# A change to a kernel

A Trainium2 kernel in Tile. Each change is traced through the code before it is run; then its result is given, and at the end why.

## The inputs

From the reference program:

~~~python
D_MODEL = 1024
BATCH = 1
SEQ = 1024
DEPTH = 1
CONV_WIDTH = D_MODEL
CONV_K = 3
HEAD_DIM = 64
N_Q_HEADS = 8
N_KV_HEADS = 2
GQA_GROUP = N_Q_HEADS // N_KV_HEADS
WINDOW = 128
BLOCK = WINDOW
ROPE_THETA = 10000.0
Q_WIDTH = N_Q_HEADS * HEAD_DIM
KV_WIDTH = N_KV_HEADS * HEAD_DIM
D_FF = 2816
FFN_CONV_K = 3
EPS = 1e-5
IN_SIZES = (CONV_WIDTH, CONV_WIDTH, CONV_WIDTH, Q_WIDTH, KV_WIDTH, KV_WIDTH, D_MODEL, D_MODEL)
IN_WIDTH = sum(IN_SIZES)
IN_SPLITS = tuple(int(c) for c in np.cumsum(IN_SIZES)[:-1])
kernel_name = "hybrid_shortconv_swa_sinks_convffn"
_drawn_inputs = setup_inputs
def setup_inputs(seed: int = 0) -> dict:
    key = jax.random.key(seed)
    ks = jax.random.split(key, 20)
    f32 = jnp.float32
    def nrm(k, shape, scale):
        return jax.random.normal(k, shape, f32) * scale
    x = jax.random.normal(ks[0], (BATCH, SEQ, D_MODEL), f32)
    positions = jnp.broadcast_to(jnp.arange(SEQ, dtype=jnp.int32), (BATCH, SEQ))
    return {
        "x": x,
        "positions": positions,
        "norm_mix_w": 1.0 + nrm(ks[1], (DEPTH, D_MODEL), 0.02),
        "w_in": nrm(ks[2], (DEPTH, D_MODEL, IN_WIDTH), D_MODEL ** -0.5),
        "b_in": nrm(ks[3], (DEPTH, IN_WIDTH), 0.02),
        "conv_mix_w": nrm(ks[4], (DEPTH, CONV_K, CONV_WIDTH), CONV_K ** -0.5),
        "w_conv_out": nrm(ks[5], (DEPTH, CONV_WIDTH, D_MODEL), CONV_WIDTH ** -0.5),
        "w_attn_out": nrm(ks[6], (DEPTH, Q_WIDTH, D_MODEL), Q_WIDTH ** -0.5),
        "b_attn_out": nrm(ks[7], (DEPTH, D_MODEL), 0.02),
        "sinks": nrm(ks[8], (DEPTH, N_Q_HEADS), 1.0),
        "w_mix_out": nrm(ks[9], (DEPTH, D_MODEL, D_MODEL), D_MODEL ** -0.5),
        "norm_ffn_w": 1.0 + nrm(ks[10], (DEPTH, D_MODEL), 0.02),
        "w_ffn_up": nrm(ks[11], (DEPTH, D_MODEL, 2 * D_FF), D_MODEL ** -0.5),
        "ffn_conv_w": nrm(ks[12], (DEPTH, FFN_CONV_K, D_FF), FFN_CONV_K ** -0.5),
        "ffn_conv_b": nrm(ks[13], (DEPTH, D_FF), 0.02),
        "w_ffn_down": nrm(ks[14], (DEPTH, D_FF, D_MODEL), D_FF ** -0.5),
        "norm_final_w": 1.0 + nrm(ks[15], (D_MODEL,), 0.02),
    }
def setup_inputs(seed=0):
    import zlib
    import numpy as np
    out = dict(_drawn_inputs(seed))
    spreads = {}
    factors = {'norm_mix_w': 2.783,
     'b_attn_out': 44.096,
     'sinks': 64.0,
     'norm_ffn_w': 12.652,
     'ffn_conv_b': 17.574,
     'norm_final_w': 8.172,
     'b_in': 3.464}
    for name, (base, spread) in spreads.items():
        noise = np.random.default_rng([zlib.crc32(name.encode()), seed]).standard_normal(out[name].shape)
        drawn = base * np.exp(spread * noise) if base else spread * noise
        out[name] = __import__('jax').numpy.asarray(drawn.astype(out[name].dtype))
    for name, factor in factors.items():
        out[name] = (out[name] * factor).astype(out[name].dtype)
    return out
~~~

## The kernel

This version passes the check below.

~~~python
from contextlib import ExitStack
import numpy as np
import concourse.bass as bass
import concourse.tile as tile
from concourse import mybir
from concourse._compat import with_exitstack
F32 = mybir.dt.float32
F32R = mybir.dt.float32r
I32 = mybir.dt.int32
AF = mybir.ActivationFunctionType
ALU = mybir.AluOpType
P = 128
D = 1024
T = 1024
KC = D // P
NT = T // P
DFF = 2816
NF = DFF // P
NG = NF // 2
HD = 64
WIN = 128
EPS = 1e-5
N_ACT = 16
N_TMP = 2
N_WARM = (16, 2, 5)
SCALE = HD ** -0.5
MAGIC = 12582912.0
TWO_PI = 6.283185307179586
NEG = -3.0e38
COL_BIN = 0
COL_CW = COL_BIN + 46
COL_BAO = COL_CW + 24
COL_FW = COL_BAO + 8
COL_FB = COL_FW + 3 * NF
COL_SINK = COL_FB + NF
N_COL = COL_SINK + 8
CST_ID = 0
CST_FREQ = 128
CST_MASK = CST_FREQ + 32
N_CST = CST_MASK + 512
U_Q, U_K, U_V = 0, 4, 5
U_C, U_X, U_B = 6, 14, 22
U_GC, U_GA = 30, 38
def pieces_of_inv_two_pi(n):
    from fractions import Fraction
    rest = 1 / (2 * Fraction(314159265358979323846264338327950288419716939937510, 10 ** 50))
    out = []
    for _ in range(n):
        e = 0
        while rest * Fraction(2) ** e < 2 ** 11:
            e += 1
        k = int(rest * Fraction(2) ** e)
        out.append(float(Fraction(k) / Fraction(2) ** e))
        rest -= Fraction(k) / Fraction(2) ** e
    return out
@with_exitstack
def hybrid_kernel(ctx, tc, x, pos, cst, pcol, norms, w_in, w_ao, w_co, w_mix, w_up, w_down, out):
    nc = tc.nc
    const = ctx.enter_context(tc.tile_pool(name="const", bufs=1))
    small = ctx.enter_context(tc.tile_pool(name="small", bufs=3))
    actp = ctx.enter_context(tc.tile_pool(name="actp", bufs=N_ACT))
    tmpp = ctx.enter_context(tc.tile_pool(name="tmpp", bufs=N_TMP))
    rawp = ctx.enter_context(tc.tile_pool(name="rawp", bufs=2))
    dram = ctx.enter_context(tc.tile_pool(name="dram", bufs=1, space=bass.MemoryType.DRAM))
    psum = tc.alloc_tile_pool(name="psum", bufs=4, space=bass.MemoryType.PSUM)
    midp = tc.alloc_tile_pool(name="midp", bufs=2)
    wp = tc.alloc_tile_pool(name="wp", bufs=3)
    edge = ctx.enter_context(tc.tile_pool(name="edge", bufs=1, side="right"))
    edge.tile([P, 744], F32, name="edge")
    big = tc.alloc_tile_pool(name="big", bufs=1, side="right")
    def act(name, dt=F32, shape=(P, T)):
        return actp.tile(list(shape), dt, name=name, tag="act")
    def tmp(name, dt=F32, shape=(P, T)):
        return tmpp.tile(list(shape), dt, name=name, tag="tmp")
    def mid(name, dt=F32, shape=(P, 4, T)):
        return midp.tile(list(shape), dt, name=name, tag="mid")
    def ps(name, shape=(P, T)):
        return psum.tile(list(shape), F32, name=name, tag="mm")
    cst_sb = const.tile([P, N_CST], F32, name="cst_sb")
    pcol_sb = const.tile([P, N_COL], F32, name="pcol_sb")
    ident = cst_sb[:, CST_ID:CST_ID + P]
    masks = [cst_sb[:, CST_MASK + 256 * i:CST_MASK + 256 * (i + 1)] for i in range(2)]
    eps = const.tile([P, 1], F32, name="eps")
    def pc(i):
        return pcol_sb[:, i:i + 1]
    def norm_weights(i):
        wb = act(f"nw{i}")
        tc.keep_in_program_order(nc.scalar.dma_start(wb, norms[i:i + 1, :].broadcast_to([P, D])))
        return wb
    def load_unit(src, name):
        raw = rawp.tile([P, 1024], F32, name=f"raw_{name}", tag="raw")
        nc.sync.dma_start(raw, src)
        return raw
    def split_unit(raw, name, spare=False, eng=None):
        if spare:
            hi, lo = act(f"wh_{name}", F32R), act(f"wl_{name}", F32R)
        else:
            hl = wp.tile([P, 2, 1024], F32R, name=f"w_{name}", tag="w")
            hi, lo = hl[:, 0], hl[:, 1]
        split(raw, hi, lo, eng)
        return hi, lo
    def unit(src, name, spare=False):
        return split_unit(load_unit(src, name), name, spare)
    def split(src, hi, lo, eng=None):
        first = nc.scalar.copy(hi, src)
        (eng or nc.vector).tensor_sub(lo, src, hi.bitcast(F32))
        return first
    def mm3(dst, ah, al, bh, bl, first, last):
        nc.tensor.matmul(dst, ah, bh, start=first, stop=False)
        nc.tensor.matmul(dst, ah, bl, start=False, stop=False)
        nc.tensor.matmul(dst, al, bh, start=False, stop=last)
    def rstd_of(sums, name):
        st = small.tile([P, 6], F32, name=f"st_{name}", tag="st")
        if len(sums) > 1:
            nc.vector.tensor_add(st[:, 0:1], sums[0], sums[1])
            sums = [st[:, 0:1]]
        nc.scalar.activation(st[:, 2:3], sums[0], AF.Sqrt, bias=eps, scale=1.0 / D)
        nc.vector.tensor_scalar(st[:, 1:2], sums[0], 1.0 / D, EPS, op0=ALU.mult, op1=ALU.add)
        nc.vector.reciprocal(st[:, 3:4], st[:, 2:3])
        nc.vector.scalar_tensor_tensor(st[:, 4:5], st[:, 3:4], st[:, 1:2], st[:, 3:4], op0=ALU.mult, op1=ALU.mult)
        nc.vector.tensor_scalar(st[:, 4:5], st[:, 4:5], -0.5, 1.5, op0=ALU.mult, op1=ALU.add)
        nc.vector.tensor_mul(st[:, 5:6], st[:, 3:4], st[:, 4:5])
        return st[:, 5:6]
    def square_sum(xt, junk, name):
        ss = small.tile([P, 1], F32, name=f"ss_{name}", tag="ss", bufs=4)
        nc.scalar.activation(junk, xt, AF.Square, accum_out=ss)
        return ss
    def norm_rows(xt, wb, name, alloc=act):
        y = alloc(f"y_{name}")
        r = rstd_of([square_sum(xt, y, name)], name)
        nc.vector.scalar_tensor_tensor(y, xt, r, wb, op0=ALU.mult, op1=ALU.mult)
        return y
    turned = {}
    def norm_cols(y, u, t, name, step=None):
        if step is not True:
            tp = turned[name] = ps(f"tp_{name}", (P, KC, P))
            for kc in range(KC):
                nc.tensor.transpose(tp[:, kc], y[:, kc * P:(kc + 1) * P], ident)
        if step is not False:
            cols = slice(t * P, (t + 1) * P)
            split(turned[name], u[:, 0, :, cols], u[:, 1, :, cols])
    def gemm_part(acc, w, u, cols, kcs=range(KC)):
        for kc in kcs:
            f = slice(kc * P, (kc + 1) * P)
            mm3(acc[:, cols], w[0][:, f], w[1][:, f], u[:, 0, kc, cols], u[:, 1, kc, cols], kc == 0, kc == KC - 1)
    halves = [slice(h * 512, (h + 1) * 512) for h in range(2)]
    def gemm_feat(w, u, name):
        acc = ps(f"ps_{name}")
        for cols in halves:
            gemm_part(acc, w, u, cols)
        return acc
    def rope_angles():
        v = nc.vector
        c = pieces_of_inv_two_pi(5)
        rt = mid("rt")
        cost, sint = [rt[:, i].rearrange("p (t a b f) -> p t a b f", t=NT, a=2, b=2) for i in range(2)]
        ang, rr, f, acc, a1, ri = [rt[:, 2 + i // 4, (i % 4) * 256:(i % 4 + 1) * 256].rearrange("p (t f) -> p t f", t=NT) for i in range(6)]
        a1r, ri, a2 = a1.bitcast(F32R), ri.bitcast(I32), ang
        yield v.tensor_copy(posf, posi)
        yield v.tensor_mul(ang, posf.unsqueeze(2).broadcast_to([P, NT, 32]),
                           cst_sb[:, CST_FREQ:CST_FREQ + 32].unsqueeze(1).broadcast_to([P, NT, 32]))
        yield v.tensor_copy(a1r, ang)
        yield v.tensor_sub(ang, ang, a1)
        yield v.tensor_scalar_mul(f, a1, c[0])
        yield v.tensor_copy(ri, f)
        yield v.tensor_copy(rr, ri)
        yield v.tensor_sub(acc, f, rr)
        v = nc.gpsimd
        for a, ci in ((a2, c[0]), (a1, c[1]), (a2, c[1]), (a1, c[2])):
            yield v.tensor_scalar_mul(f, a, ci)
            yield v.tensor_scalar_add(rr, f, MAGIC)
            yield v.tensor_scalar_sub(rr, rr, MAGIC)
            yield v.tensor_sub(f, f, rr)
            yield v.tensor_add(acc, acc, f)
        v = nc.vector
        for a, ci in ((a2, c[2]), (a1, c[3]), (a2, c[3]), (a1, c[4])):
            yield v.scalar_tensor_tensor(acc, a, ci, acc, op0=ALU.mult, op1=ALU.add)
        yield v.tensor_scalar_add(f, acc, MAGIC)
        yield v.tensor_scalar_sub(f, f, MAGIC)
        yield v.tensor_sub(ang, acc, f)
        yield v.tensor_scalar_add(acc, acc, 0.25)
        yield v.tensor_scalar_add(f, acc, MAGIC)
        yield v.tensor_scalar_sub(f, f, MAGIC)
        yield v.tensor_sub(rr, acc, f)
        for i in range(2):
            for dst, src, sign in ((cost, rr, 1), (sint, ang, 2 * i - 1)):
                nc.scalar.activation(dst[:, :, :, i], src.unsqueeze(2).broadcast_to([P, NT, 2, 32]), AF.Sin, scale=sign * TWO_PI)
        tables.extend([cost, sint])
    def turn_on(n=99):
        for _ in zip(range(n), angles):
            pass
    def rope_table(src, name):
        tp = ps(f"tp_{name}", (P, NT, P))
        for t in range(NT):
            nc.tensor.transpose(tp[:, t], src[:, t].rearrange("p a b f -> p (a b f)"), ident)
        dst = act(name)
        nc.scalar.copy(dst, tp.rearrange("p t q -> p (t q)"))
        return dst
    posi = const.tile([P, NT], I32, name="posi")
    warm = const.tile([P, 1], F32, name="warm")
    posf = const.tile([P, NT], F32, name="posf")
    u = big.tile([P, 2, KC, T], F32R, name="u1", tag="u")
    tables = []
    angles = rope_angles()
    xts, ys, early, ps_early = {}, {}, {}, {}
    zero = const.tile([P, 512], mybir.dt.bfloat16, name="zero")
    def keep_warm(n):
        z = ps("warm_up", (P, 512))
        for _ in range(n):
            nc.tensor.matmul(z, zero[:, :P], zero, start=True, stop=True)
    def load_x(t):
        xts[t] = act(f"x_{t}")
        nc.sync.dma_start(xts[t], x[t * P:(t + 1) * P, :])
    def rows_of(t):
        ys[t] = norm_rows(xts[t], wb, f"a{t}")
    def cols_of(t, step=None):
        norm_cols(ys[t], u, t, f"a{t}", step)
    def part(name, qt):
        if qt == 0:
            ps_early[name] = ps(f"ps_{name}")
        cols = slice(qt * 256, (qt + 1) * 256)
        for a, b in ((0, 0), (1, 0), (0, 1)):
            for kc in range(KC):
                f = slice(kc * P, (kc + 1) * P)
                nc.tensor.matmul(ps_early[name][:, cols], early[name][a][:, f], u[:, b, kc, cols],
                                 start=(a + b + kc) == 0, stop=b == 1 and kc == KC - 1)
    with tc.manual_schedule(engines={mybir.EngineType.PE, mybir.EngineType.Activation, mybir.EngineType.DVE, mybir.EngineType.SP, mybir.EngineType.Pool}):
        nc.vector.memset(eps, EPS)
        nc.scalar.activation(warm, eps, AF.Sqrt)
        nc.gpsimd.memset(zero, 0.0)
        keep_warm(N_WARM[0])
        load_x(0)
        nc.scalar.dma_start(posi, pos)
        nc.scalar.dma_start(cst_sb[:, CST_FREQ:CST_MASK], cst[:, CST_FREQ:CST_MASK])
        wb = act("nw0")
        nc.sync.dma_start(wb, norms[0:1, :].broadcast_to([P, D]))
        load_x(1)
        nc.sync.dma_start(cst_sb[:, :CST_FREQ], cst[:, :CST_FREQ])
        raw_k = load_unit(w_in[U_K], "k")
        load_x(2)
        load_x(3)
        raw_q0 = load_unit(w_in[U_Q], "q0")
        load_x(4)
        turn_on(2)
        rows_of(0)
        turn_on(1)
        rows_of(1)
        cols_of(0, False)
        keep_warm(N_WARM[1])
        cols_of(0, True)
        early["k"] = split_unit(raw_k, "k", eng=nc.gpsimd)
        turn_on(5)
        cols_of(1)
        keep_warm(N_WARM[2])
        raw_q1 = load_unit(w_in[U_Q + 1], "q1")
        load_x(5)
        load_x(6)
        load_x(7)
        nc.sync.dma_start(pcol_sb, pcol)
        nc.sync.dma_start(cst_sb[:, CST_MASK:], cst[:, CST_MASK:])
        rows_of(2)
        turn_on(20)
        early["q0"] = split_unit(raw_q0, "q0")
        rows_of(3)
        part("k", 0)
        cols_of(2)
        early["q1"] = split_unit(raw_q1, "q1")
        rows_of(4)
        part("q0", 0)
        cols_of(3)
        rows_of(5)
        part("q1", 0)
        part("k", 1)
        cols_of(4)
        rows_of(6)
        part("q0", 1)
        cols_of(5)
        rows_of(7)
        turn_on(4)
        part("q1", 1)
        part("k", 2)
        cols_of(6)
        turn_on(7)
        part("q0", 2)
        cols_of(7)
        turn_on()
        part("q1", 2)
        part("k", 3)
        table_cos = rope_table(tables[0], "cos")
        w_q2 = unit(w_in[U_Q + 2], "q2")
        part("q0", 3)
        table_sin = rope_table(tables[1], "sin")
        part("q1", 3)
    def rope_load(acc, col, name):
        r, sw = act(f"r_{name}"), act(f"sw_{name}")
        nc.scalar.activation(r, acc, AF.Identity, bias=pc(col))
        for b in range(4):
            o = b ^ 1
            nc.gpsimd.dma_start(sw[b * 32:(b + 1) * 32], r[o * 32:(o + 1) * 32])
        return r, sw, name
    def rope(part):
        r, sw, name = part
        q = tmp(f"q_{name}")
        nc.vector.tensor_mul(q, r, cos)
        nc.vector.tensor_mul(sw, sw, sin)
        nc.vector.tensor_add(q, q, sw)
        return q
    own = [slice(0, HD), slice(HD, P)]
    other = [own[1], own[0]]
    qs = [mid(f"qs{g}", F32R) for g in range(2)]
    ks = [act(f"ks{g}", F32R) for g in range(2)]
    kl = act("kl", F32R)
    def rope_keys(part):
        k = rope(part)
        for g in range(2):
            split(k[own[g]], ks[g][own[g]], kl[own[g]])
        for g in range(2):
            nc.vector.tensor_copy(ks[g][other[g]], ks[g][own[g]].bitcast(F32))
    def rope_queries(part, c):
        q = rope(part)
        for g in range(2):
            split(q[own[g]], qs[g][own[g], c], qs[g][other[g], c])
    turn = {"k": rope_load(ps_early["k"], COL_BIN + U_K, "k")}
    for i in range(2):
        turn[i] = rope_load(ps_early[f"q{i}"], COL_BIN + U_Q + i, f"q{i}")
    cos, sin = table_cos, table_sin
    ps_q2 = gemm_feat(w_q2, u, "q2")
    rope_keys(turn["k"])
    turn[2] = rope_load(ps_q2, COL_BIN + U_Q + 2, "q2")
    for i in range(2):
        rope_queries(turn[i], i)
    turn[3] = rope_load(gemm_feat(unit(w_in[U_Q + 3], "q3"), u, "q3"), COL_BIN + U_Q + 3, "q3")
    for i in range(2, 4):
        rope_queries(turn[i], i)
    pv = gemm_feat(unit(w_in[U_V], "v"), u, "v")
    vraw = act("vraw")
    nc.scalar.activation(vraw, pv, AF.Identity, bias=pc(COL_BIN + U_V))
    steps = [(n, g) for n in range(NT) for g in range(2)]
    fillers = [(U_GA + j, act) for j in range(8)] + [(U_C, tmp), (U_X, None)]
    filled = [None] * len(fillers)
    w_fill, ps_fill = {}, {}
    def fill_split(f, raw):
        w_fill[f] = split_unit(raw, f"fill{f}")
    def fill_part(f, h, kcs):
        if h == 0 and kcs[0] == 0:
            ps_fill[f] = ps(f"ps_fill{f}")
        gemm_part(ps_fill[f], w_fill[f], u, halves[h], kcs)
    def fill_evict(f):
        col, alloc = fillers[f]
        filled[f] = alloc(f"fill{f}")
        return nc.scalar.activation(filled[f], ps_fill[f], AF.Identity, bias=pc(COL_BIN + col))
    class Step:
        def __init__(self, i):
            self.n, self.g = steps[i]
            self.name = f"{self.n}{self.g}"
            self.queries = slice(self.n * P, (self.n + 1) * P)
        def scores(self):
            rows, g = own[self.g], self.g
            w0 = max(0, self.n - 1) * P
            kc = slice(w0, w0 + 256)
            self.s = ps(f"s{self.name}", (P, 4, 256))
            for c in range(4):
                nc.tensor.matmul(self.s[:, c], qs[g][:, c, self.queries], ks[g][:, kc], start=True, stop=False)
                nc.tensor.matmul(self.s[:, c], qs[g][rows, c, self.queries], kl[rows, kc], start=False, stop=True)
        def maxima(self):
            self.p = tmp(f"p{self.name}", F32, (P, 4, 256))
            self.st = st = small.tile([P, 5, 4], F32, name=f"sm{self.name}", tag="sm")
            for c in range(4):
                nc.vector.tensor_tensor_reduce(
                    out=self.p[:, c], in0=self.s[:, c], in1=masks[0 if self.n == 0 else 1], scale=SCALE,
                    scalar=pc(COL_SINK + 4 * self.g + c), op0=ALU.add, op1=ALU.max, accum_out=st[:, 0, c:c + 1])
            nc.vector.tensor_scalar_mul(st[:, 1], st[:, 0], -1.0)
            nc.vector.tensor_add(st[:, 3], st[:, 1], pcol_sb[:, COL_SINK + 4 * self.g:COL_SINK + 4 * self.g + 4])
        def exps(self):
            p, st = self.p, self.st
            for c in range(4):
                nc.scalar.activation(p[:, c], p[:, c], AF.Exp, bias=st[:, 1, c:c + 1], accum_out=st[:, 2, c:c + 1])
            nc.scalar.activation(st[:, 4], st[:, 3], AF.Exp)
        def norms(self):
            p, st = self.p, self.st
            nc.vector.tensor_add(st[:, 2], st[:, 2], st[:, 4])
            nc.vector.reciprocal(st[:, 3], st[:, 2])
            nc.vector.tensor_mul(p, p, st[:, 3].unsqueeze(2).broadcast_to([P, 4, 256]))
        def turn(self):
            self.pt = pt = ps(f"pt{self.name}", (P, 2, 4, P))
            for k2 in range(2):
                for c in range(4):
                    nc.tensor.transpose(pt[:, k2, c], self.p[:, c, k2 * P:(k2 + 1) * P], ident)
        def split(self):
            self.hl = [act(f"p{x}{self.name}", F32R, (P, 2, 4, P)) for x in "hl"]
            split(self.pt, *self.hl)
        def values(self):
            n0 = max(0, self.n - 1)
            self.o = ps(f"o{self.name}", (P, 4, P))
            for i in range(4):
                nc.tensor.matmul(self.o, vs[self.g][:, n0 + i // 2], self.hl[i % 2][:, i // 2], start=i == 0, stop=i == 3)
        def rest(self):
            self.os = act(f"os{self.name}", F32, (P, 4, P))
            r = other[self.g]
            return nc.scalar.copy(self.os[r], self.o[r])
        def total(self):
            r = own[self.g]
            nc.vector.tensor_add(self.os[r], self.o[r], self.os[other[self.g]])
        def store(self):
            r = own[self.g]
            return split(self.os[r], qs[0][r, :, self.queries], qs[1][r, :, self.queries])
    for f in range(2):
        fill_split(f, load_unit(w_in[U_GA + f], f"fill{f}"))
    fill_part(0, 0, range(KC))
    fill_part(0, 1, range(KC))
    tv = ps("tv", (P, NT, P))
    for t in range(NT):
        nc.tensor.transpose(tv[:, t], vraw[:, t * P:(t + 1) * P], ident)
    vs = [act(f"vs{g}", F32R, (P, NT, P)) for g in range(2)]
    for g in range(2):
        split(tv[:, :, own[g]], vs[g][:, :, own[g]], vs[g][:, :, other[g]])
    tc.keep_in_program_order(nc.scalar.activation(warm, eps, AF.Exp))
    raws = {}
    with tc.manual_schedule(engines={mybir.EngineType.PE, mybir.EngineType.Activation, mybir.EngineType.DVE}):
        st = [Step(i) for i in range(len(steps))]
        fill_part(1, 0, range(KC))
        st[0].scores()
        fill_evict(0)
        st[0].maxima()
        fill_part(1, 1, range(KC))
        st[0].exps()
        st[0].norms()
        fill_split(2, load_unit(w_in[U_GA + 2], "fill2"))
        for i, step in enumerate(st):
            nxt = st[i + 1] if i + 1 < len(st) else None
            prev = st[i - 1] if i else None
            f, h = 2 + i // 2, i % 2
            if h == 0 and f + 1 < len(fillers):
                raws[f + 1] = load_unit(w_in[fillers[f + 1][0]], f"fill{f + 1}")
            if nxt:
                nxt.scores()
            if h == 0:
                fill_evict(f - 1)
            if prev:
                prev.rest()
            step.turn()
            if nxt:
                nxt.maxima()
            if prev:
                prev.total()
            step.split()
            if nxt:
                nxt.exps()
            fill_part(f, h, range(KC))
            if nxt is st[-1]:
                nxt.norms()
            if prev:
                prev.store()
            if nxt and nxt is not st[-1]:
                nxt.norms()
            if f + 1 in raws and h == 1:
                fill_split(f + 1, raws[f + 1])
            if i == len(st) - 3:
                raw_ao = [load_unit(w_ao[q], f"ao{q}") for q in range(2)]
            if i == len(st) - 1:
                wa = [split_unit(raw_ao[0], "ao0")]
            step.values()
        st[-1].rest()
        st[-1].total()
        after_attention = st[-1].store().ins
        wa.append(split_unit(raw_ao[1], "ao1"))
    gas = filled[:8]
    def conv_c(i):
        c = tmp(f"c{i}")
        nc.scalar.activation(c, gemm_feat(unit(w_in[U_C + i], f"c{i}"), u, f"c{i}"), AF.Identity, bias=pc(COL_BIN + U_C + i))
        return c
    def conv_x(i, c, px=None):
        if px is None:
            px = gemm_feat(unit(w_in[U_X + i], f"x{i}"), u, f"x{i}")
        nc.vector.scalar_tensor_tensor(c, px, pc(COL_BIN + U_X + i), c, op0=ALU.add, op1=ALU.mult)
        t = tmp(f"cv{i}")
        nc.vector.tensor_scalar_mul(t, c, pc(COL_CW + 2 * 8 + i))
        nc.vector.scalar_tensor_tensor(t[:, 1:], c[:, :-1], pc(COL_CW + 8 + i), t[:, 1:], op0=ALU.mult, op1=ALU.add)
        nc.vector.scalar_tensor_tensor(t[:, 2:], c[:, :-2], pc(COL_CW + i), t[:, 2:], op0=ALU.mult, op1=ALU.add)
        return t
    def conv_b(i, t, z):
        pb = gemm_feat(unit(w_in[U_B + i], f"b{i}"), u, f"b{i}")
        nc.vector.scalar_tensor_tensor(t, pb, pc(COL_BIN + U_B + i), t, op0=ALU.add, op1=ALU.mult)
        split(t, z[:, i % 2, 0], z[:, i % 2, 1])
    t_0 = conv_x(0, filled[8], ps_fill[9])
    ms = gas
    for q in range(4):
        if q > 1:
            wa.append(unit(w_ao[q], f"ao{q}"))
        for jj in range(2):
            j = 2 * q + jj
            with tc.issue_after(after_attention):
                nc.scalar.activation(gas[j], gas[j], AF.Sigmoid)
            ya = ps(f"ya{j}")
            for cols in halves:
                for c in range(4):
                    f = slice((jj * 4 + c) * P, (jj * 4 + c + 1) * P)
                    mm3(ya[:, cols], wa[q][0][:, f], wa[q][1][:, f], qs[0][:, c, cols], qs[1][:, c, cols], c == 0, c == 3)
            nc.vector.scalar_tensor_tensor(ms[j], ya, pc(COL_BAO + j), gas[j], op0=ALU.add, op1=ALU.mult)
    ycs = [None] * 8
    zs = [None] * 4
    def conv_out(gr, hc):
        wc = unit(w_co[gr, hc], f"co{gr}{hc}")
        z = zs[gr]
        for jj in range(4):
            j = 4 * hc + jj
            yp = ps(f"yp{gr}{j}")
            for cols in halves:
                for k2 in range(2):
                    f = slice(k2 * 512 + jj * P, k2 * 512 + (jj + 1) * P)
                    mm3(yp[:, cols], wc[0][:, f], wc[1][:, f], z[:, k2, 0, cols], z[:, k2, 1, cols], k2 == 0, k2 == 1)
            if gr == 0:
                ycs[j] = act(f"yc{j}")
                nc.vector.tensor_copy(ycs[j], yp)
            else:
                nc.vector.tensor_add(ycs[j], yp, ycs[j])
    for gr in range(4):
        z = zs[gr] = mid(f"z{gr}", F32R, (P, 2, 2, T))
        if gr == 0:
            t = t_0
        else:
            c = conv_c(2 * gr)
            conv_out(gr - 1, 0)
            t = conv_x(2 * gr, c)
            conv_out(gr - 1, 1)
        conv_b(2 * gr, t, z)
        c = conv_c(2 * gr + 1)
        t = conv_x(2 * gr + 1, c)
        conv_b(2 * gr + 1, t, z)
    merged = []
    def gate_conv(j):
        gs = tmp(f"gc{j}")
        nc.scalar.activation(gs, gemm_feat(unit(w_in[U_GC + j], f"gc{j}"), u, f"gc{j}"), AF.Sigmoid, bias=pc(COL_BIN + U_GC + j))
        return gs
    def merge(j, gs):
        nc.vector.tensor_mul(gs, gs, ycs[j])
        nc.vector.tensor_add(gs, gs, ms[j])
        hi, lo = act(f"mh{j}", F32R), act(f"ml{j}", F32R)
        split(gs, hi, lo)
        merged.append((hi, lo))
    def token_tile(pairs, wts, t, name):
        yp = ps(f"{name}_{t}")
        tok = slice(t * P, (t + 1) * P)
        for hc in range(2):
            dst = yp[:, hc * 512:(hc + 1) * 512]
            for k, (hi, lo) in enumerate(pairs):
                wh, wl = wts[k // 2][hc]
                f = slice((k % 2) * 512, (k % 2 + 1) * 512)
                mm3(dst, hi[:, tok], lo[:, tok], wh[:, f], wl[:, f], k == 0, k == len(pairs) - 1)
        return yp
    def token_weights(w, gr, name, spare=False):
        return [unit(w[gr, hc], f"{name}{gr}{hc}", spare) for hc in range(2)]
    x1 = [None] * NT
    def add_first(t, yp):
        if t % 4 == 0:
            x1m = mid(f"x1_{t // 4}")
            for i in range(4):
                x1[t + i] = x1m[:, i]
        xr = tmp(f"xr{t}")
        tc.keep_in_program_order(nc.sync.dma_start(xr, x[t * P:(t + 1) * P, :]))
        nc.vector.tensor_add(x1[t], yp, xr)
    def add_next(t, yp):
        nc.vector.tensor_add(x1[t], yp, x1[t])
    def token_group(pairs, w, gr, name, add):
        wts = [token_weights(w, gr, name)]
        for t in range(NT):
            add(t, token_tile(pairs, wts, t, f"{name}p{gr}"))
    gs = gate_conv(0)
    conv_out(3, 0)
    gs1 = gate_conv(1)
    conv_out(3, 1)
    merge(0, gs)
    merge(1, gs1)
    for j in range(2, 4):
        merge(j, gate_conv(j))
    token_group(merged[0:2], w_mix, 0, "mx", add_first)
    for j in range(4, 6):
        merge(j, gate_conv(j))
    for j in range(6, 8):
        merge(j, gate_conv(j))
    tc.keep_in_program_order(nc.scalar.activation(warm, eps, AF.Sqrt))
    token_group(merged[2:4], w_mix, 1, "mx", add_next)
    wb = norm_weights(1)
    big.release()
    blka = tc.alloc_tile_pool(name="blka", bufs=8, side="right", reuse_waits="tile")
    xsp = dram.tile([NT, P, D], F32, name="xsp")
    hsp = dram.tile([NF, P, T], F32, name="hsp")
    def blk(pool, name, dt=F32R, shape=(P, 4, 512)):
        return pool.tile(list(shape), dt, name=name, tag="blk")
    uf = {}
    bs = {}
    banks1 = []
    def bank1(name, shape=(P, 512)):
        return banks1[0].tile(list(shape), F32, name=name, tag="mm")
    def rows2(t):
        ys[t] = norm_rows(x1[t], wb, f"b{t}", tmp)
        nc.gpsimd.dma_start(xsp[t], x1[t])
    def cols2(t):
        th, cols = t // 4, slice(t % 4 * P, (t % 4 + 1) * P)
        for kh in range(2):
            if (kh, th) not in uf:
                uf[kh, th] = blk(blka, f"uf{kh}{th}", F32)
            tp = ps(f"tp_b{t}{kh}", (P, 4, P)) if t < 6 else bank1(f"tp_b{t}{kh}", (P, 4, P))
            for kc in range(4):
                nc.tensor.transpose(tp[:, kc], ys[t][:, (kh * 4 + kc) * P:(kh * 4 + kc + 1) * P], ident)
            nc.scalar.copy(uf[kh, th][:, :, cols], tp)
    def parts_of(pool, key, name):
        if key not in bs:
            bs[key] = blk(pool, f"b{name}h"), blk(pool, f"b{name}l")
        return bs[key]
    def block_parts(pool, key, src, cols, name):
        hi, lo = parts_of(pool, key, name)
        split(src, hi[:, :, cols], lo[:, :, cols])
    whole = slice(0, 512)
    wts = [token_weights(w_mix, 2, "mx", True), token_weights(w_mix, 3, "mx")]
    raws_up, parts_up, sums_up = {}, {}, {}
    where = {1: 0, 2: 1, 4: 2}
    PLAIN = 2
    def load_up(p):
        pools = (rawp, "raw") if p == 0 else (actp, "act")
        raws_up[p] = [pools[0].tile([P, 2, 512], F32, name=f"ru{p}{i}", tag=pools[1]) for i in range(2)]
        for i in range(2):
            nc.sync.dma_start(raws_up[p][i], w_up[2 * p + 1 - i])
    def block_of(p, i):
        return raws_up[p][i // 2][:, (0, 1, 1, 0)[i]]
    def sum_up(p, j, eng):
        if p not in sums_up:
            sums_up[p] = [act(f"su{p}{i}", F32, (P, 2, 512)) for i in range(2)] if p == PLAIN else blk(blka, f"su{p}", F32)
        st = sum_of(p)
        a, b = {1: (block_of(p, 3), block_of(p, 2)), 2: (st[0], block_of(p, 0)),
                3: (block_of(p, 0), block_of(p, 3)), 4: (st[1], block_of(p, 1))}[j]
        eng.tensor_add(st[j - 1], a, b)
    def sum_of(p):
        t = sums_up[p]
        return [t[i // 2][:, i % 2] if p == PLAIN else t[:, i] for i in range(4)]
    def prep_up(p, q, eng=None, step=None):
        eng = eng or nc.vector
        src = None
        if step != 1:
            for j in {6: (1, 2), 7: (3,), 3: (4,)}.get(q, ()) if p >= PLAIN else ():
                sum_up(p, j, eng)
            parts_up[p, q] = act(f"pu{p}{q}", F32R, (P, 2, 512))
        src = block_of(p, q) if p < PLAIN else block_of(p, where[q]) if q in where else sum_of(p)[{5: 0, 6: 1, 7: 2, 3: 3}[q]]
        t = parts_up[p, q]
        if step != 1:
            nc.scalar.copy(t[:, 0], src)
        if step != 0:
            nc.vector.tensor_sub(t[:, 1], src, t[:, 0].bitcast(F32))
    banks, tabs = {}, {}
    factor = {1: "11", 2: "21", 3: "22", 4: "t4", 5: "t1", 6: "t2", 7: "t3"}
    bank_of = {1: "z", 2: "z", 6: "w", 7: "x", 4: "x", 5: "y", 3: "y"}
    def bank(p, q):
        key = p, q[0] if p < PLAIN else bank_of[q]
        if key not in banks:
            banks[key] = bank1(f"p{key[1]}{p}")
        return banks[key]
    def product(p, q):
        if p < PLAIN:
            w, (bh, bl), more, done = parts_up[p, q[1]], bs[q[2]], q[1] in (1, 2), q[1] in (1, 2)
        else:
            w, (bh, bl), more, done = parts_up[p, q], bs[factor[q]], q in (2, 4, 3), True
        dst = bank(p, q)
        for kc in range(4):
            f = slice(kc * P, (kc + 1) * P)
            first, last = kc == 0 and not more, kc == 3 and done
            for i, (a, b) in enumerate(((w[:, 0, f], bh), (w[:, 0, f], bl), (w[:, 1, f], bh))):
                nc.tensor.matmul(dst, a, b[:, kc], start=first and i == 0, stop=last and i == 2, skip_group_check=p >= PLAIN and more)
    v = nc.vector
    def copy_first(p):
        tabs[p] = act(f"uv{p}", F32, (P, 2, 512)), rawp.tile([P, T], F32, name=f"ga{p}", tag="raw"), tmp(f"gt{p}")
        nc.scalar.copy(tabs[p][0][:, 0], banks[p, "z"])
    def take_v(p):
        uv = tabs[p][0]
        v.tensor_sub(uv[:, 0], banks[p, "w"], uv[:, 0])
    def take_u(p):
        uv = tabs[p][0]
        v.tensor_add(uv[:, 1], banks[p, "x"], uv[:, 0])
    def take_22(p):
        uv, a, _ = tabs[p]
        v.tensor_sub(a[:, 512:], uv[:, 1], banks[p, "y"])
    def take_21(p):
        uv, a, t = tabs[p]
        v.tensor_add(a[:, :512], banks[p, "x"], uv[:, 0])
        nc.scalar.activation(t, a, AF.Identity, bias=pc(COL_FB + p), scale=pc(COL_FW + 2 * NF + p))
    def taps(p):
        _, a, t = tabs[p]
        v.scalar_tensor_tensor(t[:, 1:], a[:, :-1], pc(COL_FW + NF + p), t[:, 1:], op0=ALU.mult, op1=ALU.add)
        v.scalar_tensor_tensor(t[:, 2:], a[:, :-2], pc(COL_FW + p), t[:, 2:], op0=ALU.mult, op1=ALU.add)
    def silu(p):
        t = tabs[p][2]
        nc.scalar.activation(t, t, AF.Silu)
    def take_12(p):
        uv = tabs[p][0]
        v.tensor_sub(uv[:, 0], banks[p, "y"], uv[:, 0])
    def gated(p):
        uv, _, t = tabs[p]
        v.tensor_mul(t[:, :512], banks[p, "z"], t[:, :512])
        v.tensor_mul(t[:, 512:], uv[:, 0], t[:, 512:])
        nc.gpsimd.dma_start(hsp[p], t)
    def plain_first(p):
        tabs[p] = None, rawp.tile([P, T], F32, name=f"ga{p}", tag="raw"), tmp(f"gt{p}")
        nc.scalar.copy(tabs[p][1][:, :512], banks[p, "x"])
    def plain_rest(p):
        _, a, t = tabs[p]
        nc.scalar.copy(a[:, 512:], banks[p, "y"])
        nc.scalar.activation(t, a, AF.Identity, bias=pc(COL_FB + p), scale=pc(COL_FW + 2 * NF + p))
    def plain_gated(p):
        t = tabs[p][2]
        v.tensor_mul(t[:, :512], banks[p, "z"], t[:, :512])
        v.tensor_mul(t[:, 512:], banks[p, "w"], t[:, 512:])
        nc.gpsimd.dma_start(hsp[p], t)
    steps_of = {1: [(1, copy_first)], 6: [(1, take_v)], 7: [(1, take_u)], 5: [(1, take_22)], 2: [],
                4: [(1, take_21), (2, taps), (3, silu)], 3: [(1, take_12), (3, gated)],
                ("x", 2, "21"): [(1, plain_first)], ("y", 2, "22"): [(1, plain_rest), (2, taps), (3, silu)],
                ("w", 1, "22"): [(3, plain_gated)]}
    for t in range(NT):
        add_next(t, token_tile(merged[4:8], wts, t, "mxp2"))
        rows2(t)
        if t > 1:
            cols2(t - 2)
        if t == 4:
            load_up(0)
        if t == 6:
            for kh, key in ((0, "11"), (1, "21")):
                block_parts(blka, key, uf[kh, 0], whole, key)
            prep_up(0, 3)
            prep_up(0, 2)
    wp.release()
    midp.release()
    psum.release()
    banks1.append(tc.alloc_tile_pool(name="psum1", bufs=8, space=bass.MemoryType.PSUM, reuse_waits="tile"))
    blkb = tc.alloc_tile_pool(name="blkb", bufs=7, reuse_waits="tile")
    def token_sums():
        b11, b12, b21, b22 = [uf[k] for k in ((0, 0), (0, 1), (1, 0), (1, 1))]
        def first(pool, key, src):
            bs[key] = [blk(pool, f"b{key}h")]
            nc.scalar.copy(bs[key][0], src)
        def second(pool, key, src):
            bs[key].append(blk(pool, f"b{key}l"))
            v.tensor_sub(bs[key][1], src, bs[key][0].bitcast(F32))
        v.tensor_sub(b11, b11, b12)
        yield first(blkb, "t1", b11)
        v.tensor_sub(b12, b12, b22)
        yield first(blkb, "t3", b12)
        yield second(blkb, "t1", b11)
        v.tensor_add(b22, b22, b11)
        yield
        yield second(blka, "t3", b12)
        yield first(blka, "t2", b22)
        yield v.tensor_sub(b21, b21, b22)
        yield second(blkb, "t2", b22)
        yield first(blka, "t4", b21)
        yield second(blkb, "t4", b21)
    sums = token_sums()
    load_up(1)
    beside = {0: lambda: (prep_up(0, 0), prep_up(0, 1), cols2(6)), 1: lambda: (prep_up(1, 3), prep_up(1, 2)),
              2: lambda: (prep_up(1, 0), prep_up(1, 1)), 3: lambda: (cols2(7), block_parts(blkb, "12", uf[0, 1], whole, "12")),
              4: lambda: (block_parts(blkb, "22", uf[1, 1], whole, "22"), load_up(2))}
    for n in range(10):
        beside[5 + n] = lambda: next(sums)
    KEEP, EARLY = 5, 3
    begun, weights_down = {}, {}
    def down_parts(c, half, early=False):
        if c not in weights_down:
            raw = act(f"rd{half}{c}")
            nc.sync.dma_start(raw.rearrange("p (h n) -> p h n", h=2), w_down[c // 2].rearrange("h p (b n) -> p b h n", b=2)[:, c % 2])
            if early:
                w = [act(f"wd{half}{c}{i}", F32R) for i in range(2)]
            else:
                t = blk(blka, f"wd{half}{c}", F32R, (P, 2, T))
                w = [t[:, 0], t[:, 1]]
            split(raw, *w)
        else:
            w = weights_down[c]
        hr = rawp.tile([P, 512], F32, name=f"hr{half}{c}", tag="raw")
        nc.sync.dma_start(hr, hsp[c, :, half * 512:(half + 1) * 512])
        h = act(f"hp{half}{c}", F32R, (P, 2, 512))
        split(hr, h[:, 0], h[:, 1])
        return h, w
    LEAD = 6
    order = [(p, q) for p in range(PLAIN) for q in (("x", 3, "11"), ("x", 2, "21"), ("z", 0, "11"), ("z", 1, "21"))]
    order += [(p, q) for i in range(2) for p in range(PLAIN) for q in ((("y", 3, "12"), ("w", 0, "12")), (("y", 2, "22"), ("w", 1, "22")))[i]]
    order += [(p, q) for p in range(PLAIN, NF) for q in (1, 6, 7, 5, 2, 4, 3)]
    with tc.manual_schedule(engines={mybir.EngineType.PE, mybir.EngineType.Activation, mybir.EngineType.DVE, mybir.EngineType.SP}):
        for n in range(len(order) + 3):
            if n < len(order):
                product(*order[n])
            for lag in (1, 2, 3):
                if 0 <= n - lag < len(order):
                    p1, q1 = order[n - lag]
                    for l, step in steps_of.get(q1, ()):
                        if l == lag:
                            step(p1)
            if n in beside:
                beside[n]()
            for step in (1, 0):
                m = n + LEAD - step
                if m < len(order) and order[m][0] >= PLAIN:
                    if order[m][1] == 7 and step == 0 and order[m][0] + 1 < NF and order[m][0] + 1 not in raws_up:
                        load_up(order[m][0] + 1)
                    prep_up(*order[m], step=step)
            m = n + LEAD - len(order)
            if m >= 0 and m % 2 == 0 and m < 2 * EARLY:
                begun[m // 2] = down_parts(m // 2, 0, True)
    wb = norm_weights(2)
    squares = act("squares")
    def down_products(yp, i, c, hc, part):
        h, w = part
        tok = slice(i * P, (i + 1) * P)
        cols = slice(hc * 512, (hc + 1) * 512)
        mm3(yp[hc], h[:, 0, tok], h[:, 1, tok], w[0][:, cols], w[1][:, cols], c == turns[0], c == turns[-1])
    def finish(t, yp, pieces, products):
        rows = slice(t * P, (t + 1) * P)
        xt, y = tmp(f"xt{t}"), act(f"y_f{t}")
        nc.sync.dma_start(xt, xsp[t])
        sums = []
        for i, cols in enumerate(pieces):
            products(cols)
            for hc in range(cols.start // 512, cols.stop // 512):
                nc.vector.tensor_add(xt[:, halves[hc]], yp[hc], xt[:, halves[hc]])
            sums.append(square_sum(xt[:, cols], squares[:, cols], f"f{t}{i}"))
            nc.vector.tensor_mul(y[:, cols], xt[:, cols], wb[:, cols])
        r = rstd_of(sums, f"f{t}")
        if t == NT - 1:
            nc.scalar.mul(y[:, halves[0]], y[:, halves[0]], r)
            nc.sync.dma_start(out[rows, halves[0]], y[:, halves[0]])
            nc.vector.tensor_scalar_mul(y[:, halves[1]], y[:, halves[1]], r)
            nc.scalar.dma_start(out[rows, halves[1]], y[:, halves[1]])
        else:
            nc.scalar.mul(y, y, r)
            nc.sync.dma_start(out[rows, :], y)
    for half in range(2):
        yps = [[bank1(f"dnp{half}{i}{hc}") for hc in range(2)] for i in range(4)]
        turns = list(range(NF)) if half == 0 else list(range(NF - KEEP, NF)) + list(range(NF - KEEP))
        for c in turns[:-KEEP]:
            part = begun.pop(c) if c in begun else down_parts(c, half)
            weights_down.pop(c, None)
            for i in range(4):
                for hc in range(2):
                    down_products(yps[i], i, c, hc, part)
        kept = [(c, down_parts(c, half)) for c in turns[-KEEP:]]
        weights_down.update({c: part[1] for c, part in kept})
        if half == 0:
            for c in turns[-KEEP:-KEEP + 2]:
                begun[c] = down_parts(c, 1)
        for i in range(4):
            last = half == 1 and i == 3
            def products(cols):
                for hc in range(cols.start // 512, cols.stop // 512):
                    for c, part in kept:
                        down_products(yps[i], i, c, hc, part)
            finish(half * 4 + i, yps[i], halves if last else [slice(0, D)], products)
    blkb.release()
    blka.release()
    banks1[0].release()
def _units_of_columns(w, starts):
    cols = np.concatenate([np.asarray(s) for s in starts])
    v = w[:, cols].reshape(KC, P, len(starts), P)
    return np.ascontiguousarray(v.transpose(2, 1, 0, 3)).reshape(len(starts), P, KC * P)
def _units_of_row_pairs(w):
    n = w.shape[0] // (2 * P)
    v = w.reshape(n, 2, P, 2, 512)
    return np.ascontiguousarray(v.transpose(0, 3, 2, 1, 4)).reshape(n, 2, P, 1024)
def _layout(x, positions, norm_mix_w, w_in, b_in, conv_mix_w, w_conv_out, w_attn_out, b_attn_out, sinks,
            w_mix_out, norm_ffn_w, w_ffn_up, ffn_conv_w, ffn_conv_b, w_ffn_down, norm_final_w):
    a = np.arange
    q0, k0 = 3 * D, 3 * D + 512
    starts = [np.concatenate([q0 + c * HD + a(HD), q0 + (4 + c) * HD + a(HD)]) for c in range(4)]
    starts += [k0 + a(P), k0 + P + a(P)]
    for base in (D, 2 * D, 0, k0 + 2 * P, k0 + 2 * P + D):
        starts += [base + j * P + a(P) for j in range(8)]
    win = _units_of_columns(w_in[0], starts)
    rows = np.concatenate([np.concatenate([c * HD + a(HD), (4 + c) * HD + a(HD)]) for c in range(4)])
    wao = w_attn_out[0][rows].reshape(4, P, 4, 2, P).transpose(2, 1, 3, 0, 4)
    ups = []
    for i in range(NF):
        ups += [i * P + a(P), DFF + i * P + a(P)]
    cols = [
        b_in[0][np.stack(starts, 1)],
        conv_mix_w[0].reshape(3 * 8, P).T,
        b_attn_out[0].reshape(8, P).T,
        ffn_conv_w[0].reshape(3 * NF, P).T,
        ffn_conv_b[0].reshape(NF, P).T,
        np.broadcast_to(sinks[0][None, :], (P, 8)),
    ]
    cst = np.zeros((P, N_CST), np.float32)
    cst[:, CST_ID:CST_ID + P] = np.eye(P, dtype=np.float32)
    q, k = a(P)[:, None], a(256)[None, :]
    cst[:, CST_MASK:CST_MASK + 256] = np.where(k <= q, 0.0, NEG)
    rel = q + P - k
    cst[:, CST_MASK + 256:CST_MASK + 512] = np.where((rel >= 0) & (rel < WIN), 0.0, NEG)
    expo = -(2.0 * a(32)) / HD
    cst[:, CST_FREQ:CST_FREQ + 32] = np.power(10000.0, expo).astype(np.float32)
    return {
        "x": x[0],
        "pos": positions.reshape(NT, P).T,
        "cst": cst,
        "pcol": np.concatenate(cols, axis=1),
        "norms": np.stack([norm_mix_w[0], norm_ffn_w[0], norm_final_w]),
        "w_in": win,
        "w_ao": wao.reshape(4, P, 1024),
        "w_co": _units_of_row_pairs(w_conv_out[0]),
        "w_mix": _units_of_row_pairs(w_mix_out[0]),
        "w_up": _units_of_columns(w_ffn_up[0], ups),
        "w_down": _units_of_row_pairs(w_ffn_down[0]),
    }
def kernel(**inputs):
    import concourse.bacc as _bacc
    from concourse.bass_utils import run_bass_kernel_spmd as _run
    laid = _layout(**{n: np.asarray(v) for n, v in inputs.items()})
    nc = _bacc.Bacc("TRN2", target_bir_lowering=False, num_devices=1)
    arrays, args = {}, []
    for name, v in laid.items():
        v = np.ascontiguousarray(v)
        arrays[f"in_{name}"] = v
        args.append(nc.dram_tensor(f"in_{name}", v.shape, mybir.dt.from_np(v.dtype), kind="ExternalInput").ap())
    args.append(nc.dram_tensor("out_0", (T, D), F32, kind="ExternalOutput").ap())
    with tile.TileContext(nc, schedule_with_timeline_sim=True) as tc:
        hybrid_kernel(tc, *args)
    r = _run(nc, [arrays], core_ids=[0])
    return np.asarray(r.results[0]["out_0"]).reshape(1, T, D)
~~~

## The check

Each version is built for the chip and then run in the instruction-level simulator with its race detector on. The run must end, and the outputs must be finite and agree with the reference within bounds. A version can fail by a data race, a semaphore race, a deadlock, NaN or inf, wrong values, a read of memory that it has not written, or a refusal by the build. The simulator fills memory that was never written with NaN and refuses most reads of bytes that still belong to an earlier tile. Tile gives a tile its slot at its first write; tiles of one tag take their slots in the order in which the code first writes them, while other ready work may be reordered; a deadlock over slots is found when the kernel is built.

## Change 1, to the kernel above

~~~diff
--- before.py
+++ after.py
@@ -740,24 +740,23 @@
             v.tensor_sub(bs[key][1], src, bs[key][0].bitcast(F32))
         v.tensor_sub(b11, b11, b12)
         yield first(blkb, "t1", b11)
-        v.tensor_sub(b12, b12, b22)
+        nc.gpsimd.tensor_sub(b12, b12, b22)
         yield first(blkb, "t3", b12)
         yield second(blkb, "t1", b11)
         v.tensor_add(b22, b22, b11)
-        yield
         yield second(blka, "t3", b12)
+        nc.gpsimd.tensor_sub(b21, b21, b22)
         yield first(blka, "t2", b22)
-        yield v.tensor_sub(b21, b21, b22)
         yield second(blkb, "t2", b22)
         yield first(blka, "t4", b21)
         yield second(blkb, "t4", b21)
     sums = token_sums()
     load_up(1)
-    beside = {0: lambda: (prep_up(0, 0), prep_up(0, 1), cols2(6)), 1: lambda: (prep_up(1, 3), prep_up(1, 2)),
+    beside = {0: lambda: (prep_up(0, 0), prep_up(0, 1)), 1: lambda: (cols2(6), prep_up(1, 3), prep_up(1, 2)),
               2: lambda: (prep_up(1, 0), prep_up(1, 1)), 3: lambda: (cols2(7), block_parts(blkb, "12", uf[0, 1], whole, "12")),
               4: lambda: (block_parts(blkb, "22", uf[1, 1], whole, "22"), load_up(2))}
-    for n in range(10):
-        beside[5 + n] = lambda: next(sums)
+    for n in (5, 6, 7, 8, 9, 11, 12, 13):
+        beside[n] = lambda: next(sums)
     KEEP, EARLY = 5, 3
     begun, weights_down = {}, {}
     def down_parts(c, half, early=False):
~~~

### Trace

1. The diff, in order.
 - `b12 - b22` moves from DVE to Pool, in place on `uf[0,1]`.
 - The bare `yield` goes, so the `b22 + b11` add and `second(blka, "t3", ...)` share one call.
 - `b21 - b22` moves to Pool, ahead of `first(blka, "t2", b22)`, and no longer yields.
 - `cols2(6)` moves from trip 0 to trip 1: two PSUM tiles of `banks1`, `ys[6]`, `uf[*,1]`.
 - The calls of `next(sums)` go from n = 5..14 to 5, 6, 7, 8, 9, 11, 12, 13.

2. Do calls and yields match? Yields are now t1 first, t3 first, t1 second, t3 second, t2 first, t2 second, t4 first, t4 second: eight. Keys are eight. Trip 5 gives t1h, 6 the Pool sub and t3h, 7 t1l, 8 the add and t3l, 9 the b21 sub and t2h, 11 t2l, 12 t4h, 13 t4l. No `StopIteration`, and no part is left unwritten.

3. Are the Pool operands legal? Both subs act on `blka` tiles, F32 [128, 4, 512], in SBUF; the Trainium skill's PSUM page forbids Pool only PSUM. In and out have one shape, and the output equals its first input's addresses.

4. Who orders the Pool subs? `b12 - b22` needs `cols2(7)` (trip 3, ACT copies into `uf[*,1]`) and the reads in `block_parts(..., "12", uf[0, 1], ...)` at trip 3 finished. These are tile accesses, so Tile puts in the waits. `first(..., "t3", b12)` on ACT then waits for Pool. `b21 - b22` reads b22 after the DVE add of trip 8, and writes b21 after `block_parts` read it at t = 6. The later readers t4h and t4l wait on it. t2h only reads b22, as does the sub.

5. Can Pool's queue close a cycle? This `manual_schedule` lists PE, Activation, DVE and SP, so Pool's work is placed when ready. Its other work here is `nc.gpsimd.dma_start(xsp[t], x1[t])` from earlier and `hsp` stores from trip 16 on. Those stores depend on later DVE work; the subs depend only on trips up to 8. The written order is one valid order for all engines, and an in-place sub claims no slot.

6. Slots of `blka`, eight: uf00, uf10, uf01, uf11, then 11h, 11l, 21h, 21l fill it. New first writes in order: t3l, t2h, t4h, then su3.
 - t3l (trip 8) needs uf00: its last reader is now the add directly before it on DVE, earlier in code, so that closes.
 - t2h (trip 9) needs uf01, whose last reader is `second(blka, "t3", b12)` at trip 8.
 - t4h (trip 12) needs uf11, last read by t2l (trip 11) and the Pool sub (trip 9).
 - su3 comes with index 24 prepared at trip 18, after uf10 is last read at trip 13.
 Every release precedes its taker.

7. Slots of `blkb`, seven: 12h, 12l, 22h, 22l, t1h, t3h, t1l. t2l is the eighth and now comes at trip 11 rather than 12. It needs a "12" slot; the readers of "12" are products 8, 9, 10, 11. Does trip 11 come too early? `product(*order[n])` runs before `beside[n]()`, so product 11, `(1, ("w", 0, "12"))`, is already written on PE. DVE's wait there is on PE work that needs parts made by trip 2 and "12" from trip 3, so no cycle. t4l at trip 13 takes the other. "22" remains held for `factor[3]`.

8. PSUM order with `cols2(6)` at trip 1: trip 0 writes x0; trip 1 writes x0 again, then tp60, tp61; trip 2 z0; trip 3 z0, then tp70, tp71; trip 4 x1; trip 6 z1. That is eight slots in the same sequence as before. y0, w0, y1 and w1, from trip 8 on, take x0's, freed by `plain_first` at trip 2, and slots of transposes already copied out. Product 1 accumulates in its own bank, which the transposes do not share.

9. Is `ys[6]` still alive at trip 1? It is a `tmp` tile with two slots; the next tmp write is `gt0`, first written by `plain_rest` at trip 13. `uf[*,1]` is first fully read at trip 3. `prep_up(0, 0)` and `(0, 1)` stay in trip 0, ahead of products 2 and 3. `cols2` claims no act tile, so the order of that tag stands.

10. Are factors ready? Products of pair 2 read t2 at trip 17, t3 at 18, t1 at 19 and t4 at 21; the last part is made at trip 13. The arithmetic is the same fp32 subtraction; b21 still uses the summed b22.

11. Nothing found fails. The riskiest new access is t2l taking a "12" slot at trip 11, closed by `product(*order[n])` standing before `beside[n]()`. The forecast is a pass, the remaining doubt being Pool's placement among the manually ordered engines.

Verdict before the run: it passes the check (chance of passing: 89 in 100).

### Result

The version passed the check. It also gave the right result on a Trainium2 chip.

## Why change 1 passed

A near version deadlocked:

~~~text
DeadlockException: Deadlock detected!
Tile bt3l_5675 (needed by I-5676, InstTensorTensor from kernel.py::740) is waiting for a slot of tag 'blk' of pool 'blka' (bufs=8); all of that tag's slots are held by b11h_5415, b11l_5416, b21h_5419, b21l_5420, uf00_5195, uf01_5401, uf10_5202, uf11_5408.
If the tiles on a line above must be live at the same time, raise bufs= for their tag or give some of them another tag.
  line 917, in kernel: with tile.TileContext(nc, schedule_with_timeline_sim=True) as tc:
~~~

From that version to this one:

~~~diff
--- before.py
+++ after.py
@@ -744,6 +744,6 @@
         yield first(blkb, "t3", b12)
         yield second(blkb, "t1", b11)
+        v.tensor_add(b22, b22, b11)
         yield second(blka, "t3", b12)
-        v.tensor_add(b22, b22, b11)
         nc.gpsimd.tensor_sub(b21, b21, b22)
         yield first(blka, "t2", b22)
~~~

The easiest place to break was the `blka` slot that t3l takes. That tag has `bufs=8`, and eight tiles fill it: uf00, uf10, uf01, uf11 and the h and l parts of "11" and "21". The message lists exactly these as holders.

`second(blka, "t3", b12)` first writes t3l with a DVE subtraction. The "11" and "21" parts stay needed by `factor`, that subtraction itself reads uf01, and uf10 and uf11 have later readers. Only uf00 (`b11`) can be freed, and its last reader is `v.tensor_add(b22, b22, b11)`.

DVE is listed in `tc.manual_schedule`, so it runs these in written order. Here the add stands before `yield second(blka, "t3", b12)`, so uf00 is released first. In the near version the add stands after it: the subtraction waits for uf00's slot while the add that would free it is queued behind it. The message names that wait, tile `bt3l_5675`, at the `v.tensor_sub` in `second`; that the add is the missing reader follows from the code. The rule comes from the code and the message: a tile cannot take a slot whose last reader is later on its own ordered engine.

The kernel before the change also wrote the add first, with a bare `yield` between.

The trace in hindsight. The forecast was right. Step 6 decided it: "its last reader is now the add directly before it on DVE" is exactly the order that the near version reverses. Step 11 ranked t2l in `blkb` as riskiest; the near run deadlocked at t3l, which step 6 had already closed.

Step 9 is false in "`uf[*,1]` is first fully read at trip 3": that holds for `uf[0, 1]`, while `uf[1, 1]` is first read at trip 4 by `block_parts(blkb, "22", uf[1, 1], whole, "22")`. The conclusion stands, since `cols2(6)` at trip 1 comes before both reads.

The build and both runs settle the doubt about Pool's placement in step 5 for this version. No deciding line was left out.

To carry over. When steps of a manually ordered sequence are merged or moved, check for each first write into a full tag that the last reader of the tile whose slot it takes stands earlier in the written order.
